# A change to a kernel

A Trainium2 kernel in Tile. Each change is traced through the code before it is run; then its result is given, and at the end why.

## The inputs

From the reference program:

~~~python
D_MODEL = 1024
BATCH = 1
SEQ = 1024
DEPTH = 2
DEC_BATCH = 8
DEC_SEQ = 8
PAST_LEN = 8192
PAGE_SIZE = 128
N_MIXERS = 2
N_CONV_LAYERS = (DEPTH + 1) // 2
N_SSM_LAYERS = DEPTH // 2
CONV_WIDTH = 31
GROUP_SIZE = 16
N_GROUPS = D_MODEL // GROUP_SIZE
STATE_DIM = 64
D_FF = int(math.ceil(8 * D_MODEL / 3 / 256)) * 256
EPS = 1e-6
DT_MIN = 1e-3
DT_MAX = 1e-1
kernel_name = "hybrid_conformer_conv_s5_decoder_step"
~~~

The reference program's inputs, by name, type and shape:

~~~text
x_prompt: float32 [1, 1024, 1024]
x_sample: float32 [8, 8, 1024]
cache_conv: float32 [1, 8, 30, 1024]
state_ssm_re: float32 [1, 8, 64, 64]
state_ssm_im: float32 [1, 8, 64, 64]
norm_mix: float32 [2, 1024]
norm_ffn: float32 [2, 1024]
norm_final: float32 [1024]
conv_w_pw1: float32 [1, 1024, 2048]
conv_b_pw1: float32 [1, 2048]
conv_w_dw: float32 [1, 31, 1024]
conv_b_dw: float32 [1, 1024]
conv_ln_g: float32 [1, 1024]
conv_ln_b: float32 [1, 1024]
conv_w_pw2: float32 [1, 1024, 1024]
ssm_lam_re: float32 [1, 64, 64]
ssm_lam_im: float32 [1, 64, 64]
ssm_log_dt: float32 [1, 64]
ssm_b_re: float32 [1, 64, 64, 16]
ssm_b_im: float32 [1, 64, 64, 16]
ssm_c_re: float32 [1, 64, 16, 64]
ssm_c_im: float32 [1, 64, 16, 64]
ssm_d: float32 [1, 1024]
ssm_w_glu: float32 [1, 1024, 2048]
ssm_b_glu: float32 [1, 2048]
ffn_w_gate: float32 [2, 1024, 2816]
ffn_w_up: float32 [2, 1024, 2816]
ffn_w_down: float32 [2, 2816, 1024]
~~~

## The kernel

This version passes the check below. Parts that the changes do not touch are left out, as marked.

~~~python
import math
from contextlib import ExitStack, contextmanager
import concourse.bass as bass
import concourse.tile as tile
from concourse import mybir
from concourse._compat import with_exitstack
F32 = mybir.dt.float32
F32R = mybir.dt.float32r
I32 = mybir.dt.int32
AF = mybir.ActivationFunctionType
ALU = mybir.AluOpType
P = 128
D = 1024
NFB = D // P
SEQ = 1024
NB, NS = 8, 8
L = 8
NCK = SEQ // L
NCOL = NB + NCK
NT = L * NCOL
DFF = 2816
NFF = DFF // P
W = 31
HIST = W - 1
WIN = HIST + NS
NM = 5
PADC = NM - 1
YLAG = 2
LAG = 2
G, C, PS = 64, 16, 64
GF = P // C
GU = GF // 2
NU = G // GU
TU = (0, 2)
NLV = 7
EPS = 1e-6
TB = 68
CH = ((0, 408), (408, 408), (816, 272))
HT, QT = NT // 2, NT // 4
NPR, NKP = NFF // 2, NFB // 2
K_GM0, K_GF0, K_GM1, K_GF1, K_GFIN = 0, 8, 16, 24, 32
K_B1V, K_B1G, K_BDW, K_LNG, K_LNB, K_BGV, K_BGG = 40, 48, 56, 64, 72, 80, 88
K_TAP = 96
K_DREP = K_TAP + NFB * W
K_GREP = K_DREP + G
K_MC = K_GREP + G
K_MJ = K_MC + C
K_SIG = K_MJ + L
K_KR, K_KI = K_SIG + 1, K_SIG + 2
K_ID = K_SIG + 4
K_RJ = K_ID + P
NK = K_RJ + P + L
@with_exitstack
def decoder_kernel(ctx: ExitStack, tc: tile.TileContext, A):
    nc = tc.nc
    V, S, PE, GP, SP = nc.vector, nc.scalar, nc.tensor, nc.gpsimd, nc.sync
    cpool = ctx.enter_context(tc.tile_pool(name="cpool", bufs=1))
    spool = ctx.enter_context(tc.tile_pool(name="spool", bufs=2))
    wpool = ctx.enter_context(tc.tile_pool(name="wpool", bufs=3))
    bpool = ctx.enter_context(tc.tile_pool(name="bpool", bufs=32))
    psum = ctx.enter_context(tc.tile_pool(name="psum", bufs=6, space=bass.MemoryType.PSUM))
    paux = ctx.enter_context(tc.tile_pool(name="paux", bufs=2, space=bass.MemoryType.PSUM))
    dram = ctx.enter_context(tc.tile_pool(name="dram", bufs=1, space=bass.MemoryType.DRAM))
    cst = cpool.tile([P, NK], F32, name="cst")
    ident = cst[:, K_ID : K_ID + P]
    ones = cpool.tile([P, P], F32, name="ones")
    GP.memset(ones, 1.0)
    def big(name, dt=F32):
        return bpool.tile([P, NT], dt, tag="big", name=name)
    def claim(t):
        GP.memset(t[:, :1], 0.0)
    @contextmanager
    def later(n):
        at = tc.cur_priority
        tc.cur_priority = at + n
        yield
        tc.cur_priority = at
    def col(k, i=0):
        return cst[:, k + i : k + i + 1]
    def mm_bank(name):
        return psum.tile([P, 512], F32, tag="mm", name=name)
    def aux_bank(name):
        return paux.tile([P, 512], F32, tag="aux", name=name)
    def banks(name):
        return [mm_bank(f"{name}_{i}") for i in range(3)]
    def fetch_weight(src, name):
        w = wpool.tile([P, D], F32, tag="w", name=name, bufs=3)
        SP.dma_start(w, src)
        return w, name
    def split_weight(w, name):
        wh = wpool.tile([P, D], F32R, tag="wg", name=f"{name}h", bufs=6)
        S.activation(wh, w, AF.Copy)
        wl = wpool.tile([P, D], F32R, tag="wg", name=f"{name}l", bufs=6)
        V.tensor_sub(wl, w, wh.bitcast(F32))
        return wh, wl
    def load_weight(src, name):
        return split_weight(*fetch_weight(src, name))
    def product(ps, w, wcols, x, first, last, chunks=range(len(CH))):
        wh, wl = w[0][:, wcols], w[1][:, wcols]
        for i, (a, b) in enumerate(((wh, x[0]), (wh, x[1]), (wl, x[0]))):
            for c in chunks:
                o, n = CH[c]
                PE.matmul(ps[c][:, :n], a, b[:, o : o + n], start=first and i == 0, stop=last and i == 2)
    def kcols(k):
        return slice(k * P, (k + 1) * P)
    def split_scaled(x, gain, name):
        h = big(f"{name}h", F32R)
        S.activation(h, x, AF.Copy, scale=gain)
        lo = big(f"{name}l", F32R)
        V.scalar_tensor_tensor(lo, x, gain, h.bitcast(F32), op0=ALU.mult, op1=ALU.subtract)
        return h, lo
    def split(x, name):
        h = big(f"{name}h", F32R)
        S.activation(h, x, AF.Copy)
        lo = big(f"{name}l", F32R)
        V.tensor_sub(lo, x, h.bitcast(F32))
        return h, lo
    def feature_sum(accs, o, n, scale, add, name):
        nb = n // TB
        ps = aux_bank(f"{name}ps")
        for c in range(nb):
            b = o + c * TB
            for i, acc in enumerate(accs):
                PE.matmul(
                    ps[:TB, c : c + 1], acc[:, b : b + TB], ones[:, 0:1], start=i == 0, stop=i == len(accs) - 1
                )
        s = spool.tile([TB, nb], F32, tag="st", name=f"{name}s", bufs=8)
        V.tensor_scalar(s, ps[:TB, :nb], scale, add, op0=ALU.mult, op1=ALU.add)
        return s
    def inv_sqrt(s, name, E=V, between=lambda: None):
        sh = list(s.shape)
        q, t = [spool.tile(sh, F32, tag="st", name=f"{name}{i}", bufs=8) for i in "qt"]
        V.tensor_scalar(q.bitcast(I32), s.bitcast(I32), -0.5, float(0x5F3759DF), op0=ALU.mult, op1=ALU.add)
        for _ in range(3):
# ... lines 135 to 144 left out
        return q
    def diagonal(q, o, n, name, place=big, E=V):
        dg = place(f"{name}dg")
        nb = n // TB
        E.tensor_mul(
            dg[:TB, :n].rearrange("p (c t) -> p c t", t=TB),
            ident[:TB, :TB].unsqueeze(1).to_broadcast([TB, nb, TB]),
            q[:, :nb].unsqueeze(2).to_broadcast([TB, nb, TB]),
        )
        return dg
    def spread(q, out, o, n, name, place=big, at=0):
        dg = diagonal(q, o, n, name, place)
        for i, (co, cn) in enumerate(CH):
            if o <= co < o + n:
                ps = aux_bank(f"{name}p{i}")
                PE.matmul(ps[:, :cn], ones[:TB], dg[:TB, co - o : co - o + cn], start=True, stop=True)
                S.activation(out[:, co - at : co - at + cn], ps[:, :cn], AF.Copy)
    def spread_steps(q, ps, o, n, name, E):
        dg = diagonal(q, o, n, name, E=E)
        for j in range(o // NCOL, (o + n) // NCOL):
            PE.matmul(
                ps[:, :NCOL],
                cst[:TB, K_RJ + L - j : K_RJ + L - j + P],
                dg[:TB, j * NCOL - o : (j + 1) * NCOL - o],
                start=o == HT and j == o // NCOL,
                stop=o == QT and j == (o + n) // NCOL - 1,
            )
    class SquareSum:
        def __init__(self, name, piece=big, pool=lambda fb, o: False):
            self.name, self.piece, self.pool, self.k = name, piece, pool, 0
            self.acc, self.begun = None, set()
        def add(self, x, fb, o=0, n=NT):
            c = slice(o, o + n)
            E = GP if self.pool(fb, o) else V
            if self.acc is None:
                self.acc = big(f"{self.name}acc")
            acc = self.acc[:, c]
            if o not in self.begun:
                self.begun.add(o)
                S.activation(acc, x[:, c], AF.Square)
            else:
                self.k += 1
                t = self.piece(f"{self.name}sq{self.k}")
                S.activation(t[:, :n], x[:, c], AF.Square)
                E.tensor_add(acc, acc, t[:, :n])
        def inv(self, o, n, E=V):
            nm = f"{self.name}_{o}"
            return inv_sqrt(feature_sum([self.acc], o, n, 1.0 / D, EPS, nm), nm, E)
# ... lines 193 to 195 left out
    for fb in range(NFB):
# ... lines 197 to 202 left out
    for fb in range(NFB):
# ... lines 204 to 206 left out
    ss = SquareSum("r0")
    for fb in range(NFB):
        ss.add(xt[fb], fb)
    q = ss.inv(0, NT)
    rs = big("rs")
    spread(q, rs, 0, NT, "rs")
    prev = cpool.tile([TB, NT // TB], F32, name="prev")
    V.tensor_copy(prev, q)
    ssm = {}
    def ssm_parameters():
# ... lines 217 to 222 left out
        def small(keep=False, w=1):
            if keep:
                n[0] += 1
                return cpool.tile(cp, F32, name=f"sk{n[0]}")
            place = next(p for p in scratch if p[1] + w <= NT // G)
            t, o = place
            place[1] = o + w
            return t[:, o * G : (o + w) * G]
# ... lines 231 to 257 left out
        V.tensor_scalar(q, q, magic, None, op0=ALU.subtract)
# ... lines 259 to 272 left out
        V.tensor_scalar(fh, fh, 768.0, None, op0=ALU.subtract)
# ... lines 274 to 276 left out
        zc = cpool.tile([P, NLV, G], F32, name="zc")
        zs = cpool.tile([P, NLV, G], F32, name="zs")
# ... lines 279 to 282 left out
        V.tensor_scalar(tq, tr, magic, None, op0=ALU.add)
        V.tensor_scalar(tq, tq, magic, None, op0=ALU.subtract)
# ... lines 285 to 288 left out
        V.tensor_scalar(tq, tr, magic, None, op0=ALU.add)
        V.tensor_scalar(tq, tq, magic, None, op0=ALU.subtract)
# ... lines 291 to 307 left out
        V.tensor_scalar(zsf, zsf, col(K_SIG), None, op0=ALU.mult)
# ... lines 309 to 312 left out
        V.tensor_scalar(nr, ar, 1.0, None, op0=ALU.subtract)
# ... lines 314 to 325 left out
        V.tensor_scalar(t1, cfi, col(K_KI), None, op0=ALU.mult)
        V.scalar_tensor_tensor(kcr, cfr, col(K_KR), t1, op0=ALU.mult, op1=ALU.add)
        V.tensor_scalar(t1, cfr, col(K_KI), None, op0=ALU.mult)
        V.scalar_tensor_tensor(kci, cfi, col(K_KR), t1, op0=ALU.mult, op1=ALU.subtract)
        def cmul(outr, outi, xr, xi):
            V.tensor_mul(t1, xr, ar)
            V.tensor_mul(t2, xi, ai)
            V.tensor_sub(outr, t1, t2)
            V.tensor_mul(t1, xr, ai)
            V.tensor_mul(t2, xi, ar)
            V.tensor_add(outi, t1, t2)
        Ar = cpool.tile([P, G, L + 1], F32, name="Ar")
        Ai = cpool.tile([P, G, L + 1], F32, name="Ai")
# ... lines 339 to 352 left out
        ed = dram.tile([2, C, L, G, P], F32, name="edup")
        ssm.update(Ar=Ar, Ai=Ai, m8=m8, zc=zc, zs=zs, kcr=kcr, kci=kci, p8=p8, q8=q8, e=e, et=et, ed=ed)
        for nm in ("v1", "w1", "tt", "tc", "ts"):
            ssm[nm] = [dram.tile([P, D], F32, name=f"st_{nm}{fb}") for fb in range(NFB)]
    def transpose_powers():
        e, et = ssm["e"], ssm["et"]
        for b in range(2):
            ps = aux_bank(f"et{b}")
            for j in range(4):
                jj = b * 4 + j
                PE.transpose(ps[:, j * P : (j + 1) * P], e[:, jj * P : (jj + 1) * P], ident)
            S.activation(et[:, b * 512 : (b + 1) * 512], ps, AF.Copy)
    def replicate_powers(c0, n):
        et, ed = ssm["et"], ssm["ed"]
        for c in range(c0, c0 + n):
            for r in range(2):
                S.dma_start(
                    ed[r, c].rearrange("j g h -> g j h"),
                    et[r * G : (r + 1) * G, : L * P].rearrange("g (j h) -> g j h", h=P),
                )
    def ssm_tables(pool, u):
        fb, half = u // 2, u % 2
# ... lines 375 to 377 left out
        def buf():
            n[0] += 1
            if pool is None:
                return big(f"b{u}_{n[0]}")[:, :576]
            return pool.tile([P, 576], F32, tag="b", name=f"b{u}_{n[0]}", bufs=5)
        def keep(t, kind):
            SP.dma_start(ssm[kind][fb][:, half * 512 : (half + 1) * 512], t[:, :512])
# ... lines 385 to 389 left out
        bw = bv[:, :512].rearrange("p (r g q) -> p r g q", r=2, q=PS)
        yield
        sb = [P, 2, GU, PS]
        V.tensor_mul(bw, bw, cst[:, K_GREP + g0 : K_GREP + g0 + GU].unsqueeze(1).unsqueeze(3).to_broadcast(sb))
# ... lines 394 to 402 left out
        else:
            bc = pool.tile([P, 5, GU, C], F32, tag="bc", name=f"bc{u}", bufs=1)
            xb = pool.tile([P, 3, GU, C], F32, tag="xb", name=f"xb{u}", bufs=1)
# ... lines 406 to 421 left out
        V.tensor_mul(x0, x0, bc[:, 4])
        xr = buf()
        S.activation(
            xr[:, :512].rearrange("p (g c j) -> p g c j", c=C, j=L),
            x0.unsqueeze(3).to_broadcast([P, GU, C, L]),
            AF.Copy,
        )
        yield
        ps = aux_bank(f"kr{u}")
        for g in range(GU):
            PE.matmul(ps[:, g * P : (g + 1) * P], xr[:, g * P : (g + 1) * P], wev[:, g, :, :L], start=True, stop=True)
        V.tensor_mul(
            dd,
# ... lines 435 to 442 left out
        V.tensor_scalar(tv, kv, col(K_MJ, 0), None, op0=ALU.mult)
# ... lines 444 to 448 left out
    def rotations(fb):
        gs = slice(fb * GF, (fb + 1) * GF)
        tcos, tsin, t1 = [big(f"rot{fb}_{i}") for i in range(3)]
        cv, sv, tmp = [t[:, :D].rearrange("p (g n) -> p g n", n=NCK) for t in (tcos, tsin, t1)]
        GP.tensor_copy(cv[:, :, 0], ssm["zc"][:, 0, gs])
        GP.tensor_copy(sv[:, :, 0], ssm["zs"][:, 0, gs])
        for lv in range(NLV):
            k = 1 << lv
# ... lines 457 to 461 left out
            ta = tmp[:, :, :k]
            GP.tensor_mul(c1, c0, ck)
            GP.tensor_mul(ta, s0, sk)
            GP.tensor_sub(c1, c1, ta)
            GP.tensor_mul(s1, s0, ck)
            GP.tensor_mul(ta, c0, sk)
            GP.tensor_add(s1, s1, ta)
        SP.dma_start(ssm["tc"][fb], tcos[:, :D])
        SP.dma_start(ssm["ts"][fb], tsin[:, :D])
    ASUM = {
# ... lines 472 to 479 left out
    BSUM = {
# ... lines 481 to 488 left out
    def operand(out, n, spec, get, E, temp):
        x = get(spec[0])
        if len(spec) > 1:
            t = temp()
            (E.tensor_add if spec[2] > 0 else E.tensor_sub)(t, x, get(spec[1]))
            x = t
        S.activation(out[:, :n], x, AF.Copy)
        V.tensor_sub(out[:, n : 2 * n], x, out[:, :n].bitcast(F32))
    def halfprod(ps, a, ac, an, b, first, last, subs=(0, 1), at=0):
        for i, (ah, bh) in enumerate(((0, 0), (0, 1), (1, 0))):
            for s in subs:
                bo = bh * HT + s * QT
                mm = PE.matmul(
                    ps[s - at][:, :QT],
                    a[:, ah * an + ac : ah * an + ac + P],
                    b[:, bo : bo + QT],
                    start=first and i == 0,
                    stop=last and i == 2,
                )
        return mm
    xd = [[dram.tile([P, NT], F32, name=f"xd{i}_{fb}") for fb in range(NFB)] for i in range(2)]
    td = [[dram.tile([P, 2, NT], F32, name=f"td{i}_{q}") for q in range(NPR)] for i in range(2)]
    class Mixed:
        def __init__(self, layer, gain, name, scale, pool):
            self.layer, self.gain, self.name, self.scale, self.pool = layer, gain, name, scale, pool
            self.k, self.xs, self.b, self.ratio = 0, [], {}, None
            self.ss = SquareSum(name, self.temp, lambda fb, o: fb < NFB - 2)
        def temp(self, nm=""):
            self.k += 1
            return self.pool.tile([P, HT], F32, tag="tmp", name=f"{self.name}t{self.k}", bufs=2)
        def feed(self, fb):
            x = xt[fb]
            SP.dma_start(xd[self.layer][fb], x)
            t = x if fb < NFB - 2 else big(f"{self.name}xs{fb}")
            squares = lambda: [self.ss.add(x, fb, o, HT) for o in (0, HT)]
            if t is x:
                squares()
            V.scalar_tensor_tensor(t, x, col(self.gain, fb), self.scale, op0=ALU.mult, op1=ALU.mult)
            self.xs.append(t)
            if fb % 2 and fb < NFB - 1:
                self.combine(4, fb // 2)
            if t is not x:
                squares()
        def combine(self, i, p):
            def get(w):
                return self.xs[2 * p + int(w[0]) - 1][:, (int(w[1]) - 1) * HT : int(w[1]) * HT]
            self.b[i, p] = big(f"{self.name}b{i}_{p}", F32R)
            operand(self.b[i, p], HT, BSUM[i], get, V if p == NKP - 1 or p % 2 and i != 4 else GP, self.temp)
        def some(self, i):
            for p in range(NKP):
                if (i, p) not in self.b:
                    self.combine(i, p)
        def before(self, i):
            if i == 4:
                self.some(4)
                self.some(2)
        def after(self, i, last):
            if i == 4:
                self.some(3)
                self.sums_after = last
            elif i == 2:
                with tc.issue_after(self.sums_after.ins):
                    q = self.ss.inv(0, NT)
                t = spool.tile([TB, NT // TB], F32, tag="st", name=f"{self.name}ratio", bufs=8)
                V.reciprocal(t, prev)
                V.tensor_mul(q, q, t)
                self.ratio = big(f"{self.name}r")
                with tc.issue_after(last.ins):
                    spread(q, self.ratio, 0, NT, f"{self.name}r")
                self.some(5)
# ... lines 559 to 561 left out
    def ffn_up(layer, name, mixed, tp, extra=None):
# ... lines 563 to 572 left out
        def seven(kind, q, c, done, first=False):
            raw = {}
            nm = f"{name}{kind}{q}"
            for k, h in enumerate((("11", "22"), ("21", "12"))):
                w = wpool.tile([P, D], F32, tag="w", name=f"{nm}_{k}", bufs=3)
                SP.dma_start(w, A[kind][layer, q, :, k * D : (k + 1) * D])
                for i, b in enumerate(h):
                    raw[b] = w[:, i * 512 : (i + 1) * 512]
            for i, share in shares.items():
                g = wpool.tile([P, D], F32R, tag="wg", name=f"{nm}a{i}", bufs=6)
                operand(g, 512, ASUM[i], raw.get, GP, lambda: tp.tile([P, 512], F32, tag="ws", name=f"{nm}s{i}", bufs=2))
                ps = [mm_bank(f"{nm}m{i}_{s}") for s in range(2)]
                if first:
                    mixed.before(i)
                for p in range(NKP):
                    mm = halfprod(ps, g, p * P, 512, comb[i, p], p == 0, p == NKP - 1)
                if first:
                    mixed.after(i, mm)
                for w, sign, begin, last in share:
                    for s in range(2):
                        t, m = c[w][:, s * QT : (s + 1) * QT], ps[s][:, :QT]
                        if begin:
                            S.activation(t, m, AF.Copy, scale=float(sign))
                        else:
                            (V.tensor_add if sign > 0 else V.tensor_sub)(t, t, m)
                    if last:
                        done(w)
        for q in range(NPR):
            t0, t1 = big(f"{name}t{q}_0"), big(f"{name}t{q}_1")
            c = {"11": t0[:, :HT], "12": t0[:, HT:], "21": t1[:, :HT], "22": t1[:, HT:]}
            def gated(w):
                o = (int(w[1]) - 1) * HT
                r = mixed.ratio[:, o : o + HT]
                GP.tensor_mul(c[w], c[w], r)
                S.activation(c[w], c[w], AF.Silu)
                GP.tensor_mul(c[w], c[w], r)
            seven("gate", q, c, gated, q == 0)
            if extra is not None:
                extra(2 * q)
            t = big(f"{name}u{q}")
            u = {"21": t[:, :HT], "12": t[:, HT:]}
            u.update({w: mixed.temp() for w in ("11", "22")})
            def product(w):
                (V if w[0] == "1" else GP).tensor_mul(c[w], c[w], u[w])
            seven("up", q, u, product)
            SP.dma_start(td[layer][q][:, 0], t0)
# ... lines 619 to 621 left out
    def ffn_down(layer, name, on_chunk, on_block, before_last, tp):
        order = (2, 4, 6, 1, 3, 5, 7)
        into = {
            4: (("21", 1), ("11", 1)),
            2: (("21", 1), ("22", -1)),
            6: (("22", 1),),
            1: (("11", 1), ("22", 1)),
            3: (("12", 1), ("22", 1)),
            5: (("12", 1), ("11", -1)),
            7: (("11", 1),),
        }
        NJ = NFB // 2
        kept = {}
        def raw(side, w, p, i):
            pp = p // 2
            key = (side, w, pp, i if side == "b" and w in ("12", "21") else 0)
            n = 512 if side == "a" else HT
            if key not in kept:
                t = kept[key] = big(f"{name}{side}{w}_{pp}_{i}")
                m = min(2, NPR - 2 * pp)
                if side == "a":
                    k = ("11", "22", "21", "12").index(w)
                    SP.dma_start(
                        t[:, : m * n].rearrange("p (t c) -> p t c", t=m),
                        A["down"][layer, k, 2 * pp : 2 * pp + m].rearrange("t p c -> p t c"),
                    )
                else:
                    for e in range(m):
                        par, o = int(w[0]) - 1, (int(w[1]) - 1) * HT
                        SP.dma_start(t[:, e * n : (e + 1) * n], td[layer][2 * pp + e][:, par, o : o + HT])
            return kept[key][:, (p % 2) * n : (p % 2 + 1) * n]
        def operands(i, p, ahead=False):
            if ahead and p >= 6:
                ga = big(f"{name}da{i}_{p}", F32R)
            else:
                ga = wpool.tile([P, D], F32R, tag="wg", name=f"{name}da{i}_{p}", bufs=6)
            if ahead and p >= 3:
                gb = big(f"{name}db{i}_{p}", F32R)
            else:
                gb = tp.tile([P, NT], F32R, tag="bg", name=f"{name}db{i}_{p}", bufs=3)
            nm = f"{name}d{i}_{p}"
            operand(
                ga, 512, ASUM[i], lambda w: raw("a", w, p, i), GP,
                lambda: tp.tile([P, 512], F32, tag="ws", name=f"{nm}s", bufs=2),
            )
            operand(
                gb, HT, BSUM[i], lambda w: raw("b", w, p, i), V,
                lambda: tp.tile([P, HT], F32, tag="bs", name=f"{nm}t", bufs=2),
            )
            return ga, gb
        def quarter(j, w):
            o = (int(w[1]) - 1) * HT
            return xr[2 * j + int(w[0]) - 1][:, o : o + HT]
        def collect(i, j, bank, s):
            for w, sign in into[i]:
                c = quarter(j, w)[:, s * QT : (s + 1) * QT]
                (V.tensor_add if sign > 0 else V.tensor_sub)(c, c, bank[:, :QT])
        def piece(nm):
            return tp.tile([P, HT], F32, tag="bs", name=nm, bufs=2)
        ss = SquareSum(f"{name}n", piece)
        def done(j, w, o=None, n=HT):
            fb = 2 * j + int(w[0]) - 1
            o = (int(w[1]) - 1) * HT if o is None else o
            if on_block is not None:
                on_block(fb, o, n)
            return fb, o
        xr = []
        for i in order[:-1]:
            ps = []
            for j in range(NJ):
                bank = mm_bank if j < 3 else aux_bank
                ps.append([bank(f"{name}d{i}_{j}_{s}") for s in range(2)])
            groups = [(0, 1)] + [(p,) for p in range(2, NPR - 2)] + [(NPR - 2, NPR - 1)]
            for g in groups:
                ops = [operands(i, p) for p in g]
                for j in range(NJ):
                    for p, (ga, gb) in zip(g, ops):
                        halfprod(ps[j], ga, j * P, 512, gb, p == 0, p == NPR - 1)
            if not xr:
                for fb in range(NFB):
                    xr.append(big(f"{name}xr{fb}"))
                    SP.dma_start(xr[fb], xd[layer][fb])
                xt[:] = xr
            for j in range(NJ):
                for s in range(2):
                    collect(i, j, ps[j][s], s)
                if i == 4:
                    done(j, "21")
                if i == 3:
                    fb, o = done(j, "22")
                    ss.add(xr[fb], fb, o, HT)
                if i == 5:
                    fb, o = done(j, "12")
                    ss.add(xr[fb], fb, o, HT)
        for j in range(NJ):
            for s in range(2):
                ss.add(xr[2 * j + 1], 2 * j + 1, s * QT, QT)
        if before_last is not None:
            before_last()
        i = order[-1]
        after = iter(())
        ops = []
        def chunk(o):
            nonlocal after
            before, after = after, on_chunk(ss, o, QT)
            for _ in before:
                pass
        chunk(HT)
        chunk(HT + QT)
        for s in range(2):
            bank = [mm_bank(f"{name}d{i}_{j}_{s}") for j in range(NJ)]
            if s == 0:
                for p in range(NPR):
                    ops.append(operands(i, p, True))
                    for j in range(NJ):
                        halfprod([bank[j]], ops[p][0], j * P, 512, ops[p][1], p == 0, p == NPR - 1, (s,), s)
                    next(after, None)
            for j in range(NJ):
                if s == 1:
                    for p in range(NPR):
                        halfprod([bank[j]], ops[p][0], j * P, 512, ops[p][1], p == 0, p == NPR - 1, (s,), s)
                    next(after, None)
                collect(i, j, bank[j], s)
                fb, o = done(j, "11", s * QT, QT)
                ss.add(xr[fb], fb, o, QT)
            chunk(s * QT)
        for _ in after:
            pass
    yt = []
    with tc.tile_pool(name="conv", bufs=2) as cv:
        def pointwise(fb):
            if fb == 0:
                wv, wg = first_w
            else:
                wv = load_weight(A["pw1"][fb], f"pv{fb}")
                wg = load_weight(A["pw1"][NFB + fb], f"pg{fb}")
            pv, pg = banks(f"pv{fb}"), banks(f"pg{fb}")
            if fb == 0:
                for k in range(NFB):
                    product(pv, wv, kcols(k), xn[k], k == 0, k == NFB - 1)
                    product(pg, wg, kcols(k), xn[k], k == 0, k == NFB - 1)
            else:
                for p, w in ((pv, wv), (pg, wg)):
                    for k in range(NFB):
                        product(p, w, kcols(k), xn[k], k == 0, k == NFB - 1)
            v, sg = big(f"v{fb}"), big(f"sg{fb}")
            for p, (o, n) in zip(pv, CH):
                V.tensor_mul(v[:, o : o + n], p[:, :n], rs[:, o : o + n])
            for p, (o, n) in zip(pg, CH):
                V.tensor_mul(sg[:, o : o + n], p[:, :n], rs[:, o : o + n])
            S.activation(sg, sg, AF.Sigmoid, bias=col(K_B1G, fb))
            V.scalar_tensor_tensor(v, v, col(K_B1V, fb), sg, op0=ALU.add, op1=ALU.mult)
            return v
        def toeplitz(wr, fb, q):
            shp = [P, 2 * NM, C, L]
            t = cv.tile(shp, F32, tag="tz", name=f"tz{fb}_{q}", bufs=3)
            (V if fb >= NFB - 2 and q % 2 else GP).tensor_mul(
                t,
                wr[:, q * 2 * NM : (q + 1) * 2 * NM].unsqueeze(2).to_broadcast(shp),
                cst[:, K_MC : K_MC + C].unsqueeze(1).unsqueeze(3).to_broadcast(shp),
            )
            return t
        def relayout(fb, v):
            f0 = slice(fb * P, (fb + 1) * P)
            vj = v.rearrange("p (j n) -> p j n", n=NCOL)
            vs = dram.tile([P, L, NCK], F32, name=f"vs{fb}")
            SP.dma_start(vs, vj[:, :, NB:])
            u = big(f"u{fb}")
            uv = u[:, : GF * (PADC + NCK)].rearrange("p (g n) -> p g n", g=GF)
            GP.memset(uv[:, :, :PADC], 0.0)
            SP.dma_start(uv[:, :, PADC:], vs.rearrange("(g c) j n -> (c j) g n", g=GF))
            tail = cv.tile([P, L, 4], F32, tag="tail", name=f"tail{fb}")
            V.tensor_copy(tail, vj[:, :, NCOL - 4 :])
            SP.dma_start(A["vtail"][f0], tail)
            win = cv.tile([P, NB, WIN], F32, tag="win", name=f"win{fb}")
# ... lines 797 to 806 left out
            wr = cv.tile([P, GF * NM, L], F32, tag="wr", name=f"wr{fb}")
            SP.dma_start(wr, A["wrep"][fb])
            return uv, wr, y
        def depthwise(fb, uv, wr, y):
            yu = big(f"yu{fb}")
            yuv = yu[:, : GF * NCK].rearrange("p (g n) -> p g n", g=GF)
            ys = dram.tile([P, L, NCK], F32, name=f"ys{fb}")
# ... lines 814 to 853 left out
        def deviations(fb):
            V.scalar_tensor_tensor(yt[fb], yt[fb], col(K_BDW, fb), ln["c"], op0=ALU.add, op1=ALU.subtract)
            if fb == 0:
                S.activation(ln["q"], yt[fb], AF.Square)
            else:
                t = big(f"lnd{fb}")
                S.activation(t, yt[fb], AF.Square)
                V.tensor_add(ln["q"], ln["q"], t)
        staged, ln = [], {}
        silu = spool.tile([P, 1], F32, tag="silu", name="silu", bufs=1)
        GP.memset(silu, 0.0)
        for fb in range(NFB + LAG):
            if fb == 1:
                with later(400):
                    ssm_parameters()
            if 2 <= fb < 4:
# ... lines 870 to 872 left out
            if fb < NFB:
                staged.append(relayout(fb, pointwise(fb)))
            if 2 <= fb < NFB:
                rotations(fb - 2)
            if fb >= LAG:
                k = fb - LAG
                evac = depthwise(k, *staged[k])
                yt.append(staged[k][2])
                if k > 0:
                    with tc.issue_after(evac.ins):
                        moments(k - 1)
    with tc.tile_pool(name="lnp", bufs=2) as lp:
        def chunk_tile(tag, name, bufs=2):
            return lp.tile([P, CH[0][1]], F32, tag=tag, name=name, bufs=bufs)
# ... lines 887 to 896 left out
        def sums(o, n):
            nb = n // TB
            ps = aux_bank(f"ln{o}")
            for i, x in enumerate((ln["s"], ln["q"])):
                for k in range(nb):
                    at = i * nb + k
                    b = o + k * TB
                    mm = PE.matmul(ps[:TB, at : at + 1], x[:, b : b + TB], ones[:, 0:1], start=True, stop=True)
                    if o > 0 or i + k > 0:
                        tc.keep_in_program_order(mm)
            var, sm = [lp.tile([TB, nb], F32, tag="ls", name=f"ls{o}_{i}", bufs=6) for i in range(2)]
            V.tensor_scalar(sm, ps[:TB, :nb], 1.0 / D, None, op0=ALU.mult)
            V.tensor_scalar(var, ps[:TB, nb : 2 * nb], 1.0 / D, EPS, op0=ALU.mult, op1=ALU.add)
            return var, sm
        def scales(o, n, var, sm, between):
            sq = lp.tile(list(sm.shape), F32, tag="lm", name=f"lm{o}", bufs=2)
            V.tensor_mul(sq, sm, sm)
            V.tensor_sub(var, var, sq)
            between()
            q = inv_sqrt(var, f"lv{o}", between=between)
            V.tensor_mul(sm, sm, q)
            out = []
            for nm, t in (("r", q), ("m", sm)):
                out.append(chunk_tile(f"ln{nm}", f"ln{nm}{o}", 2))
                spread(t, out[-1], o, n, f"l{nm}{o}", lambda x: chunk_tile("dg", x), o)
            return out
        yn = [(big(f"n{fb}h", F32R), big(f"n{fb}l", F32R)) for fb in range(NFB)]
        def apply(o, n, lr, lm):
            c = slice(o, o + n)
            def low(fb):
                h, lo = yn[fb]
                V.tensor_sub(lo[:, c], yt[fb][:, c], h[:, c].bitcast(F32))
            last = [None, None]
            for fb in range(NFB):
                y = yt[fb][:, c]
                if fb > 1:
                    with tc.issue_after(last[fb % 2].ins):
                        V.tensor_mul(y, y, lr[:, :n])
                else:
                    V.tensor_mul(y, y, lr[:, :n])
                last[fb % 2] = V.tensor_sub(y, y, lm[:, :n])
                S.activation(y, y, AF.Silu, bias=col(K_LNB, fb), scale=col(K_LNG, fb))
                S.activation(yn[fb][0][:, c], y, AF.Copy)
                if fb > 0:
                    low(fb - 1)
                yield
            low(NFB - 1)
        work = iter(())
        stats = [sums(o, n) for o, n in CH]
        for (o, n), st in zip(CH, stats):
            pair = scales(o, n, *st, lambda: next(work, None))
            for _ in work:
                pass
            work = apply(o, n, *pair)
        for _ in work:
            pass
    xt = []
    with ExitStack() as st:
        mix, tp, tab = [st.enter_context(tc.tile_pool(name=nm, bufs=2)) for nm in ("mix0", "up0", "tab")]
        ahead = 3
        p2w = [load_weight(A["pw2"][fb], f"pw2_{fb}") for fb in range(ahead)]
        p2p = [[None] * len(CH) for _ in range(ahead)]
        for ci in range(len(CH)):
            for fb in range(ahead):
                p2p[fb][ci] = mm_bank(f"p2_{fb}_{ci}")
            for k in range(NFB):
                for fb in range(ahead):
                    product(p2p[fb], p2w[fb], kcols(k), yn[k], k == 0, k == NFB - 1, (ci,))
            if ci == 0:
                for fb in range(NFB):
                    xt.append(big(f"xr{fb}"))
                    SP.dma_start(xt[fb], A["xT"][fb * P : (fb + 1) * P])
            for fb in range(ahead):
                o, n = CH[ci]
                V.tensor_add(xt[fb][:, o : o + n], xt[fb][:, o : o + n], p2p[fb][ci][:, :n])
        scale0 = big("scale0")
        spread(prev, scale0, 0, NT, "scale0")
        mixed = Mixed(0, K_GF0, "f0", scale0, mix)
        for fb in range(ahead):
            mixed.feed(fb)
        for fb in range(ahead, NFB):
            t = xt[fb]
            w = load_weight(A["pw2"][fb], f"pw2_{fb}")
# ... lines 980 to 984 left out
            mixed.feed(fb)
            if fb < ahead + 2:
                rotations(NFB - 2 + fb - ahead)
            if fb == ahead:
                for u in range(TU[0], TU[1]):
                    with later(1000):
                        for _ in ssm_tables(tab, u):
                            pass
        def tables(f):
            if f < NU - TU[1]:
                for _ in ssm_tables(tab, f + TU[1]):
                    pass
        ffn_up(0, "f0", mixed, tp, tables)
    stash = {}
    def load_stash(fb):
        stash[fb] = {}
        for nm in ("v1", "w1", "tt", "tc", "ts"):
            if fb >= 3 and nm in ("tc", "ts"):
                t = wpool.tile([P, D], F32, tag="wg", name=f"ld_{nm}{fb}", bufs=6)
            else:
                t = big(f"ld_{nm}{fb}")
            SP.dma_start(t[:, :D], ssm[nm][fb])
            stash[fb][nm] = t
    hs = [dram.tile([P, L, NCOL], F32, name=f"hs{fb}") for fb in range(NFB)]
    rsu = cpool.tile([P, NCOL], F32, name="rsu")
    step_ps = []
    def store_x(fb, o, n):
        js = slice(o // NCOL, (o + n) // NCOL)
        SP.dma_start(hs[fb][:, js], xt[fb][:, o : o + n].rearrange("p (j n) -> p j n", n=NCOL))
    def step_scales(ss, o, n):
        E = V if o == QT else GP
        q = ss.inv(o, n, E)
        V.tensor_copy(prev[:, o // TB : (o + n) // TB], q)
        yield
        yield
        if not step_ps:
            step_ps.append(aux_bank("steps"))
        spread_steps(q, step_ps[0], o, n, f"steps{o}", E)
    with tc.tile_pool(name="down0", bufs=2) as tp:
        ffn_down(0, "f0", step_scales, store_x, lambda: load_stash(0), tp)
    yn = []
    su = {}
    def load_u(fb):
        su[fb] = big(f"su{fb}").rearrange("p (g n) -> p g n", g=GF)
        return SP.dma_start(su[fb], hs[fb].rearrange("(g c) j n -> (c j) g n", g=GF))
    with tc.tile_pool(name="ssm", bufs=6) as sm:
        s0 = sm.tile([P, G, NB], F32, tag="s0", name="s0", bufs=1)
        pend = sm.tile([P, G, NB], F32, tag="pend", name="pend", bufs=1)
        fc = sm.tile([P, G], F32, tag="fc", name="fc", bufs=1)
        fs = sm.tile([P, G], F32, tag="fs", name="fs", bufs=1)
        def swapped(fb):
            if fb == 0:
                for h in range(2):
                    x = su[fb][:, h * GU : (h + 1) * GU]
                    V.tensor_mul(x, x, step_ps[0][:, :NCOL].unsqueeze(1).to_broadcast([P, GU, NCOL]))
                V.tensor_copy(rsu, step_ps[0][:, :NCOL])
            else:
                GP.tensor_mul(su[fb], su[fb], rsu.unsqueeze(1).to_broadcast([P, GF, NCOL]))
            st = stash[fb]
            v1 = st["v1"][:, :D].rearrange("p (g h q) -> p g h q", h=2, q=PS)
            v1s = big(f"v1s{fb}")
            v1x = v1s[:, :D].rearrange("p (g h q) -> p g h q", h=2, q=PS)
# ... lines 1047 to 1053 left out
        def state_inputs(fb, hf):
            st, uv = stash[fb], su[fb]
            pst = aux_bank(f"pq{fb}_{hf}")
            p1 = [mm_bank(f"p1_{fb}_{hf}_{pr}") for pr in range(2)]
            halves[fb, hf] = p1, pst
            for k in range(GU):
                gl = hf * GU + k
                p1v = p1[k // 2][:, : 2 * NCOL].rearrange("p (g n) -> p g n", g=2)
                PE.matmul(
                    p1v[:, k % 2], st["v1v"][:, gl].rearrange("p h q -> p (h q)"), uv[:, gl], start=True, stop=True
                )
                PE.matmul(
                    pst[:, k * NCK : (k + 1) * NCK],
                    st["v1x"][:, gl].rearrange("p h q -> p (h q)"),
                    uv[:, gl, NB:],
                    start=True,
                    stop=True,
                )
        def states(fb, hf):
# ... lines 1073 to 1079 left out
            rot, rt, cw = [sm.tile([P, 576], F32, tag="r", name=f"r{fb}_{hf}_{i}") for i in range(3)]
# ... lines 1081 to 1108 left out
            halves[fb, hf] = cwv, swv
        def outputs(fb, hf, yu):
            st, uv = stash[fb], su[fb]
            cwv, swv = halves.pop((fb, hf))
            for pr in range(2):
                py = (mm_bank if pr == 0 else aux_bank)(f"py{fb}_{hf}_{pr}")
                pyv = py[:, : 2 * NCOL].rearrange("p (g n) -> p g n", g=2)
                for i in range(2):
                    k = pr * 2 + i
                    gl = hf * GU + k
                    gc = slice(gl * P, (gl + 1) * P)
                    PE.matmul(pyv[:, i], st["tt"][:, gc], uv[:, gl], start=True, stop=False)
                    PE.matmul(pyv[:, i], st["w1"][:, gc], cwv[:, k, :NCOL], start=False, stop=False)
                    PE.matmul(pyv[:, i], st["w1s"][:, gc], swv[:, k, :NCOL], start=False, stop=True)
                gl = hf * GU + pr * 2
                S.activation(yu[:, gl * NCOL : (gl + 2) * NCOL], py[:, : 2 * NCOL], AF.Gelu_apprx_tanh)
        gs = [dram.tile([P, L, NCOL], F32, name=f"gs{fb}") for fb in range(NFB)]
        def store_y(fb, yu):
            S.dma_start(gs[fb].rearrange("(g c) i n -> (c i) g n", g=GF), yu.rearrange("p (g n) -> p g n", g=GF))
        def load_y(fb):
            y = big(f"sy{fb}")
            SP.dma_start(y.rearrange("p (j n) -> p j n", j=L), gs[fb])
            return y
        def halved(fb, y):
            h, lo = big(f"g{fb}h", F32R), big(f"g{fb}l", F32R)
            S.activation(h, y, AF.Copy)
            GP.tensor_sub(lo, y, h.bitcast(F32))
            return h, lo
        first = load_u(0)
        swapped(0)
        with tc.issue_after(first.ins):
            load_stash(1)
            load_u(1)
# ... lines 1142 to 1147 left out
        for fb in range(NFB):
# ... lines 1149 to 1154 left out
            for hf in range(2):
# ... lines 1156 to 1158 left out
                elif fb + 1 < NFB:
                    state_inputs(fb + 1, 0)
                outputs(fb, hf, yu)
            store_y(fb, yu)
            if fb + 2 < NFB:
                swapped(fb + 2)
            if fb > 0:
                yn.append(halved(fb - 1, y))
            if fb >= YLAG:
                product(pg0, wg0, kcols(fb - YLAG), yn[fb - YLAG], fb == YLAG, False)
        yn.append(halved(NFB - 1, load_y(NFB - 1)))
        fx = sm.tile([P, G], F32, tag="fx", name="fx", bufs=1)
        for i in range(2):
# ... lines 1172 to 1174 left out
        s0x = sm.tile([P, G, NB], F32, tag="s0x", name="s0x", bufs=1)
# ... lines 1176 to 1182 left out
    with ExitStack() as st:
        mix, tp = [st.enter_context(tc.tile_pool(name=nm, bufs=2)) for nm in ("mix1", "up1")]
        xt = []
        for fb in range(NFB):
            t = big(f"xg{fb}")
            SP.dma_start(t, hs[fb].rearrange("p j n -> p (j n)"))
            xt.append(t)
            wv = load_weight(A["glu"][fb], f"gv{fb}")
            if fb == 0:
                wg, pg, done = wg0, pg0, NFB - YLAG
            else:
                wg, pg, done = load_weight(A["glu"][NFB + fb], f"gg{fb}"), banks(f"gg{fb}"), 0
            pv = banks(f"gv{fb}")
            for k in range(done):
                if fb == 0:
                    product(pv, wv, kcols(k), yn[k], k == 0, False)
                else:
                    product(pg, wg, kcols(k), yn[k], k == 0, k == NFB - 1)
            for k in range(done, NFB):
                product(pg, wg, kcols(k), yn[k], k == 0, k == NFB - 1)
            for k in range(done if fb == 0 else 0, NFB):
                product(pv, wv, kcols(k), yn[k], k == 0, k == NFB - 1)
            sg = big(f"gs_{fb}")
            for p, (o, n) in zip(pg, CH):
                S.activation(sg[:, o : o + n], p[:, :n], AF.Sigmoid, bias=col(K_BGG, fb))
            for p, (o, n) in zip(pv, CH):
                V.scalar_tensor_tensor(
                    sg[:, o : o + n], p[:, :n], col(K_BGV, fb), sg[:, o : o + n], op0=ALU.add, op1=ALU.mult
                )
            V.tensor_add(xt[fb], xt[fb], sg)
            if fb == 0:
                scale1 = big("scale1")
                spread(prev, scale1, 0, NT, "scale1")
                mixed = Mixed(1, K_GF1, "f1", scale1, mix)
            mixed.feed(fb)
        ffn_up(1, "f1", mixed, tp)
    def finish(ss, o, n):
        q = ss.inv(o, n)
        yield
        def place(nm):
            return fin.tile([P, HT], F32, tag="bs", name=nm, bufs=2)
        dg = diagonal(q, o, n, f"fin{o}", place)
        ps = aux_bank(f"fin{o}")
        PE.matmul(ps[:, :n], ones[:TB], dg[:TB, :n], start=True, stop=True)
        rs = place(f"fin{o}r")
        S.activation(rs[:, :n], ps[:, :n], AF.Copy)
        share = {HT: 4, HT + QT: 4, 0: 2}.get(o, 1)
        w = 2 if o == QT else 4
        yield
        for fb0 in range(0, NFB, w):
            y = big(f"o{fb0}_{o}")[:, : w * n].rearrange("p (f n) -> p f n", f=w)
            for k in range(w):
                fb = fb0 + k
                if fb < share:
                    tc.keep_in_program_order(
                        S.activation(y[:, k], xt[fb][:, o : o + n], AF.Copy, scale=col(K_GFIN, fb))
                    )
                    GP.tensor_mul(y[:, k], y[:, k], rs[:, :n])
                else:
                    V.scalar_tensor_tensor(
                        y[:, k], xt[fb][:, o : o + n], col(K_GFIN, fb), rs[:, :n], op0=ALU.mult, op1=ALU.mult
                    )
            out = A["yT"][fb0 * P : (fb0 + w) * P, o : o + n].rearrange("(f p) n -> p f n", p=P)
            SP.dma_start(out, y)
            yield
    with tc.tile_pool(name="down1", bufs=2) as fin:
        ffn_down(1, "f1", finish, None, None, fin)
_OUT = {
    "yT": (D, NT),
    "vtail": (D, L, 4),
    "vwin": (D, NB, WIN),
    "stp": (P, G),
    "sts": (P, G, NB),
}
def _layout(i):
# ... lines 1258 to 1263 left out
    def blocks(w):
        k, n = w.shape
        return w.reshape(k // P, P, n // P, P).transpose(2, 1, 0, 3).reshape(n // P, P, k)
# ... lines 1267 to 1270 left out
    def paired(w):
        w = w.reshape(-1, 2, P, w.shape[1] // (2 * P), 2, P)
        return [w[:, k, :, :, m] for m, k in quarters]
    def up(w):
        return np.stack([q.transpose(2, 1, 0, 3) for q in paired(w)], axis=2).reshape(NPR, P, 4 * NKP * P)
    a["gate"] = np.stack([up(w) for w in i["ffn_w_gate"]])
    a["up"] = np.stack([up(w) for w in i["ffn_w_up"]])
    a["down"] = np.stack([np.stack(paired(w)).reshape(4, NPR, P, D // 2) for w in i["ffn_w_down"]])
    def feat(v):
        return v.reshape(-1, P).T
# ... lines 1281 to 1297 left out
    def per_channel(v):
        return np.repeat(v.reshape(G, C).T, L, axis=0)
# ... lines 1300 to 1317 left out
    def states(v):
        return np.concatenate([v.T, v.T], axis=0)
# ... lines 1320 to 1332 left out
def _unlayout(r, cache):
    import numpy as np
    y = r["yT"].reshape(D, L, NCOL)
    y_sample = y[:, :, :NB].transpose(2, 1, 0)
    y_prompt = y[:, :, NB:].transpose(2, 1, 0).reshape(1, SEQ, D)
    tail = r["vtail"].transpose(2, 1, 0).reshape(4 * L, D)[4 * L - HIST :]
    win = r["vwin"].transpose(1, 2, 0)[:, NS:]
    stp = r["stp"].reshape(2, PS, G).transpose(0, 2, 1)
    sts = r["sts"].reshape(2, PS, G, NB).transpose(0, 3, 2, 1)
    out = (y_prompt, y_sample, tail[None, None], win[None], stp[0][None, None], stp[1][None, None], sts[0][None], sts[1][None])
    return tuple(np.ascontiguousarray(o) for o in out)
def kernel(**inputs):
# ... lines 1345 to 1349 left out
    arrays = _layout({k: _np.asarray(v) for k, v in inputs.items()})
    nc = _bacc.Bacc("TRN2", target_bir_lowering=False, num_devices=1)
    aps = {}
    for k, v in arrays.items():
        aps[k] = nc.dram_tensor(f"in_{k}", v.shape, _mybir.dt.from_np(v.dtype), kind="ExternalInput").ap()
    for k, shape in _OUT.items():
        aps[k] = nc.dram_tensor(f"out_{k}", shape, F32, kind="ExternalOutput").ap()
    with _tile.TileContext(nc, schedule_with_timeline_sim=True) as tc:
        decoder_kernel(tc, aps)
    r = _run(nc, [{f"in_{k}": v for k, v in arrays.items()}], core_ids=[0])
# ... lines 1360 to 1362 left out
~~~

## The check

Each version is built for the chip and then run in the instruction-level simulator with its race detector on. The run must end, and the outputs must be finite and agree with the reference within bounds. A version can fail by a data race, a semaphore race, a deadlock, NaN or inf, wrong values, a read of memory that it has not written, or a refusal by the build. The simulator fills memory that was never written with NaN and refuses most reads of bytes that still belong to an earlier tile. Tile gives a tile its slot at its first write; tiles of one tag take their slots in the order in which the code first writes them, while other ready work may be reordered; a deadlock over slots is found when the kernel is built. The race detector takes semaphore waits and drains, with what follows from them, as order. Queue order serves between TensorE's matmuls and transposes, except in the row-tile case below; on another engine it does not order a compute instruction's write after an earlier compute instruction's read, whatever the distance. It also counts as data races, when nothing orders them, two engines on one PSUM bank and 32-partition quadrant, reads included; two matmuls from different row tiles of one tiling mode into one bank and quadrant; and two Pool instructions in which different Q7 cores both read or both write the same 16 partitions, the cores being counted from each operand's start partition. A wait on an engine's compute instruction covers its earlier compute instructions. Most reads of SBUF or PSUM bytes last written under another tensor's name are refused, padding included.

## Change 1, to the kernel above

~~~diff
--- before.py
+++ after.py
@@ -650,12 +650,13 @@
                         par, o = int(w[0]) - 1, (int(w[1]) - 1) * HT
                         SP.dma_start(t[:, e * n : (e + 1) * n], td[layer][2 * pp + e][:, par, o : o + HT])
             return kept[key][:, (p % 2) * n : (p % 2 + 1) * n]
-        def operands(i, p, ahead=False):
-            if ahead and p >= 6:
+        def operands(i, p):
+            last = i == order[-1]
+            if last and p < NPR - 6:
                 ga = big(f"{name}da{i}_{p}", F32R)
             else:
                 ga = wpool.tile([P, D], F32R, tag="wg", name=f"{name}da{i}_{p}", bufs=6)
-            if ahead and p >= 3:
+            if last and p < NPR - 3:
                 gb = big(f"{name}db{i}_{p}", F32R)
             else:
                 gb = tp.tile([P, NT], F32R, tag="bg", name=f"{name}db{i}_{p}", bufs=3)
@@ -678,14 +679,14 @@
                 (V.tensor_add if sign > 0 else V.tensor_sub)(c, c, bank[:, :QT])
         def piece(nm):
             return tp.tile([P, HT], F32, tag="bs", name=nm, bufs=2)
-        ss = SquareSum(f"{name}n", piece)
+        ss = SquareSum(f"{name}n", piece, lambda fb, o: o >= HT or fb % 2)
         def done(j, w, o=None, n=HT):
             fb = 2 * j + int(w[0]) - 1
             o = (int(w[1]) - 1) * HT if o is None else o
             if on_block is not None:
                 on_block(fb, o, n)
             return fb, o
-        xr = []
+        xr, early = [], []
         for i in order[:-1]:
             ps = []
             for j in range(NJ):
@@ -697,6 +698,8 @@
                 for j in range(NJ):
                     for p, (ga, gb) in zip(g, ops):
                         halfprod(ps[j], ga, j * P, 512, gb, p == 0, p == NPR - 1)
+                if i == order[-2] and g[0] >= 5:
+                    early.append(operands(order[-1], len(early)))
             if not xr:
                 for fb in range(NFB):
                     xr.append(big(f"{name}xr{fb}"))
@@ -719,34 +722,50 @@
         if before_last is not None:
             before_last()
         i = order[-1]
-        after = iter(())
-        ops = []
-        def chunk(o):
-            nonlocal after
-            before, after = after, on_chunk(ss, o, QT)
-            for _ in before:
+        ops = early
+        gens = []
+        def follow(k, mm):
+            with tc.issue_after(mm.ins):
+                next(gens[k], None)
+        def begin(o, mm):
+            gens.append(on_chunk(ss, o, QT))
+            follow(-1, mm)
+        def outputs(k):
+            for _ in gens[k]:
                 pass
-        chunk(HT)
-        chunk(HT + QT)
-        for s in range(2):
-            bank = [mm_bank(f"{name}d{i}_{j}_{s}") for j in range(NJ)]
-            if s == 0:
-                for p in range(NPR):
-                    ops.append(operands(i, p, True))
-                    for j in range(NJ):
-                        halfprod([bank[j]], ops[p][0], j * P, 512, ops[p][1], p == 0, p == NPR - 1, (s,), s)
-                    next(after, None)
+        bank = [mm_bank(f"{name}d{i}_{j}_0") for j in range(NJ)]
+        for p in range(NPR):
+            if p >= len(ops):
+                ops.append(operands(i, p))
             for j in range(NJ):
-                if s == 1:
-                    for p in range(NPR):
-                        halfprod([bank[j]], ops[p][0], j * P, 512, ops[p][1], p == 0, p == NPR - 1, (s,), s)
-                    next(after, None)
-                collect(i, j, bank[j], s)
-                fb, o = done(j, "11", s * QT, QT)
-                ss.add(xr[fb], fb, o, QT)
-            chunk(s * QT)
-        for _ in after:
-            pass
+                mm = halfprod([bank[j]], ops[p][0], j * P, 512, ops[p][1], p == 0, p == NPR - 1, (0,))
+            if p in (5, 6):
+                begin(HT + (p - 5) * QT, mm)
+            if p in (8, 9):
+                follow(p - 8, mm)
+        def end(j, s):
+            collect(i, j, bank[j], s)
+            fb, o = done(j, "11", s * QT, QT)
+            ss.add(xr[fb], fb, o, QT)
+        for j in range(NJ):
+            end(j, 0)
+        bank = [mm_bank(f"{name}d{i}_{j}_1") for j in range(NJ)]
+        for j in range(NJ):
+            for p in range(NPR):
+                mm = halfprod([bank[j]], ops[p][0], j * P, 512, ops[p][1], p == 0, p == NPR - 1, (1,), 1)
+            if j < NJ - 1:
+                end(j, 1)
+            if j == 0:
+                begin(0, mm)
+                outputs(0)
+            if j == 1:
+                follow(2, mm)
+                outputs(1)
+            if j == 2:
+                outputs(2)
+        end(NJ - 1, 1)
+        begin(QT, mm)
+        outputs(3)
     yt = []
     with tc.tile_pool(name="conv", bufs=2) as cv:
         def pointwise(fb):
@@ -1015,7 +1034,6 @@
         E = V if o == QT else GP
         q = ss.inv(o, n, E)
         V.tensor_copy(prev[:, o // TB : (o + n) // TB], q)
-        yield
         yield
         if not step_ps:
             step_ps.append(aux_bank("steps"))
~~~

### Trace

1. The diff, hunk by hunk.
- `operands`: drops `ahead`. For i = 7, ga comes from `big` when p < 5 and from tag "wg" (6 slots) for p = 5..10; gb comes from `big` when p < 8 and from tag "bg" (3 slots) for p = 8..10.
- `SquareSum(..., lambda fb, o: o >= HT or fb % 2)`: some `tensor_add(acc, acc, t)` move from VectorE to GpSimd.
- `xr, early = [], []`: a new list.
- Group loop: during i = 5, operands of i = 7 are built early; touches tags "big", "ws", "bs" and `kept`.
- Last product: rewritten with `follow`, `begin`, `outputs`, `end`; touches "mm" and "aux" banks, `tc.issue_after`, and the generators `step_scales` and `finish`.
- `step_scales`: one `yield` removed.

2. Constants. NT = 1088, HT = 544, QT = 272, NPR = 11, NJ = 4, TB = 68. `groups` = (0,1), (2), ..., (8), (9,10). `g[0] >= 5` holds for (5), (6), (7), (8), (9,10), so `early` gets p = 0..4. For these `p < NPR - 6` and `p < NPR - 3` hold, so ga and gb are both `big`: 10 tiles. They take no "wg" or "bg" slot from i = 5.

3. Do "wg" and "bg" suffice in the last product, where every operand lives until s = 1? ga p = 5..10 needs 6 "wg" slots and gb p = 8..10 needs 3 "bg" slots, exactly the counts. Earlier holders are i = 5 operands, released by i = 5 matmuls, which wait on nothing later. `load_stash(0)` uses `big` because `fb >= 3` is false. These two tags close.

4. What raw tiles do the early operands add? ASUM and BSUM are left out. The key is `(side, w, pp, i if side == "b" and w in ("12", "21") else 0)`. The four "a" quarters give 6 tiles each, 24 in all if each were kept to its last use, and b11/b22 give 6 each; a tile is released after its last reader, so the live set depends on which products read which quarter. With the usual seven-product table (M5 = (A11+A12)·B22, M7 = (A12−A22)(B21+B22)), which matches the printed `into` signs, i = 5 and 7 together read a11, a12, a22, b22, plus fresh b21 tiles keyed by 7. This table is inferred, not printed.

5. Count "big" (32 slots) during i = 5 under that table. Live: xr 8, `ss.acc` 1, a12 6, a22 6, b22 6 = 27, plus a11, used by i = 1, 3, 5 and so 6 tiles at the start of i = 5: 33, over the limit of the passing code. The count disagrees, so the inferred table or key use is not the real one: the `quarters` mapping in `_layout` and the tables are left out. The base is therefore not fixed by the printed lines; step 6 counts differences instead.

6. Differences. In the passing code the `big` operands (ga 6..10, gb 3..10: 13 tiles) are written late in the last product, when raw tiles of low pp have been released. After the change there are also 13 (ga 0..4, gb 0..7), but 10 are written during i = 5. Each early pair adds 2 tiles and frees raw tiles only per pp: after p = 1 the pp = 0 tiles, after p = 3 the pp = 1 tiles (two "a" tiles and one "b" tile each if M7 has that form, while its b21 tile comes and goes). By group (5), i = 5 has released its own-only raw tiles for pp = 0..2. Net over the five early pairs: +10 − 6, +1 for the open b21 tile at pp = 2, against 5 to 6 tiles freed by i = 5. Then layer 0 adds 5 stash tiles, then gb 5..7 add 3 while pp = 2, 3 free about 7. The peak stays near the start-of-i = 5 level plus the stash; whether it passes 32 cannot be formed. `xr` is already allocated at i = 2.

7. "bs" (2 slots): early gb temporaries are written and read within `operand`. In layer 1, `finish` places dg and rs in "bs". Code order: `follow(0)` writes dg(HT), rs(HT); dg is released by its matmul; rs(HT) lives until `outputs(0)`, after s = 1, j = 0. p = 9: `operands(7, 9)` takes a temporary in the free slot and releases it. `follow(1)` writes dg(HT+QT) into the free slot, then rs(HT+QT) needs a slot.

8. Which slot does rs(HT+QT) get? dg(HT+QT) is released by its matmul, which needs only an aux bank, so rs(HT+QT) takes it. Now both "bs" slots hold rs(HT) and rs(HT+QT). Next in code: p = 10, `operands(7, 10)`, whose gb temporary is `tp.tile([P, HT], F32, tag="bs", ...)` when BSUM[7] has two terms, and `end(j, 0)` with `ss.add(xr[fb], fb, 0, QT)`. Offset 0 is already in `begun` from the loop `ss.add(xr[2 * j + 1], ..., s * QT, QT)`, so each call takes `self.piece`, tag "bs". In layer 1 `tp` is `fin`, so the tag is the same. These tiles are first written after both rs tiles and need one of them released.

9. Can an rs be released? rs(HT) is read in `outputs(0)`, by GpSimd `tensor_mul` and VectorE `scalar_tensor_tensor`. Their inputs are xt columns 544..815, complete after i = 5, rs, and `y = big(...)`. `outputs` is not under `issue_after`. Other ready work may be reordered, so data alone allows them early. But y is a "big" tile, first written in code order within its tag: earlier "big" tiles are gb 5..7 and raw tiles up to pp = 5. The raw b tile for p = 10 is written by DMA, before the temporary, and needs no "bs". `begin(0, mm)` allocates only "st" and aux tiles. `keep_in_program_order` sits on the ScalarE copies for fb < share = 4, in `outputs(0)`.

10. Does that copy wait on blocked work? Its program predecessors on ScalarE include the `AF.Copy` of gb p = 10, which reads the temporary, and `S.activation(t[:, :n], x[:, c], AF.Square)` of `end(j, 0)`, which writes a "bs" piece. Kept in program order, the copy of y[:, 0] follows these. They wait for a "bs" slot; the slot waits for `GP.tensor_mul(y[:, k], y[:, k], rs[:, :n])`; that waits for the copy. rs(HT+QT) has share 4 too and the same chain. That is a cycle. In the passing code only one rs is live while further "bs" tiles are asked for. The exact reach of `keep_in_program_order` is not stated by the Trainium skill; if it holds the copy only behind other marked instructions, the cycle opens.

11. Remaining places. Layer 0: `step_ps` holds one aux bank from `follow(0)`, `feature_sum` uses the other; order HT, HT+QT, 0, QT keeps `start` first and `stop` last. `outputs(3)` finishes each generator. "mm": 4 + 4 banks over 6 slots, released by `collect`. GpSimd adds touch SBUF only, all 128 partitions aligned, and Tile orders them.

12. Weighing. No race or value fault appears. Both "bs" slots held by long-lived rs tiles while later "bs" tiles are requested, with the releasing readers behind program-ordered copies, should give a slot deadlock at build.

Verdict before the run: it deadlocks (chance of passing: 30 in 100).

### Result

The version deadlocked.

~~~text
DeadlockException: Deadlock detected!
Tile f1d7_2_1_24790 (needed by I-24923, InstMatmult from kernel.py::501) is waiting for a slot of tag 'mm' of pool 'psum' (bufs=6); all of that tag's slots are held by f1d7_0_0_24518, f1d7_0_1_24788, f1d7_1_0_24519, f1d7_1_1_24789, f1d7_2_0_24520, f1d7_3_0_24521.
Tile f1d7_10t_24756 (needed by I-24757, InstTensorTensor from kernel.py::493) is waiting for a slot of tag 'bs' of pool 'down1' (bufs=2); all of that tag's slots are held by fin544r_24718, fin816r_24746.
If the tiles on a line above must be live at the same time, raise bufs= for their tag or give some of them another tag.
  line 1375, in kernel: with _tile.TileContext(nc, schedule_with_timeline_sim=True) as tc:
~~~

## Trying a fix

Step 8 found it: fin544r and fin816r are the two rs tiles holding both "bs" slots of down1; f1d7_10t is the p = 10 temporary. The "mm" line follows: f1d7_0_0 to f1d7_3_0 await that operand. rs needs another tag; "w" is idle here.

~~~diff
--- before.py
+++ after.py
@@ -1243,5 +1243,5 @@
         ps = aux_bank(f"fin{o}")
         PE.matmul(ps[:, :n], ones[:TB], dg[:TB, :n], start=True, stop=True)
-        rs = place(f"fin{o}r")
+        rs = wpool.tile([P, D], F32, tag="w", name=f"fin{o}r", bufs=3)
         S.activation(rs[:, :n], ps[:, :n], AF.Copy)
         share = {HT: 4, HT + QT: 4, 0: 2}.get(o, 1)
~~~

Tag "w" has three slots, and the second ffn_down requests none; in program order at most two rs tiles live together. "bs" then holds only short-lived temporaries, squares and dg tiles, so p = 10 completes and its "mm" banks drain. No memory is added. Layer 0 has no such long-lived tile. The remaining risk is a fault in the race check or another tag that the deadlock hid; the "big" count after p = 10 leaves room. Chance of passing: 80 in 100.

The patched version passed the check.

The run confirms that moving `rs` out of "bs" is enough: the build ends and the check passes, in the simulator and not on a chip. The patch cures the fault. It keeps the change's two open generators and gives up nothing of the change, only using slots of "w" that stood idle in this phase. The run does not show what kept the `rs` readers waiting. The message also offers a higher `bufs=` for the tag; that was not tried.

## Why change 1 failed

The rule: a tile keeps its slot until its last access, read or write, has finished, and a tag has only `bufs` slots. Before the change, `chunk` drained each generator before the next was advanced, which protected "bs". The change advances the second generator while the first still stands at a `yield`, its readers postponed to `outputs(0)`.

On a chip. The build stops while the instructions are being ordered, so no program exists and nothing reaches a chip.

The trace in hindsight. Step 8 decided it. The message settles that BSUM[7] has two terms. It does not name step 10's link through `keep_in_program_order`, which stays likely.

Step 11 is false in "`outputs(3)` finishes each generator": it drains only `gens[3]`. In layer 0 the second `next`, made by `follow(0)` to `follow(2)`, ends the other three; in layer 1 `outputs(0)` to `outputs(2)` do. Step 11 also passed over "mm" without noting that `collect` of the four s = 0 banks waits on p = 10.

Steps 4 to 6 rested on a guessed ASUM/BSUM table; the message lists no wait on "big". Step 5's count of 33 is false even under that table: a12 is first read at i = 5, so its six tiles are not live at the start of i = 5. The count there is 27, and it does not refute the table. Step 12's "No race or value fault appears" could not be tested by the failing build; the patched version showed none in the check.

To carry over. When a change moves a generator's `next` calls away from the loop that drains it, list the tiles it holds across each `yield` by tag. See that the slots of `bufs` that they leave suffice for the other tiles of that tag that must be live at one time before their last reader. A full tag is a deadlock where the release of its tiles waits, directly or through other work, for the tile that asks for a slot.
